# A change to a kernel

A Trainium2 kernel in Tile. Each change is traced through the code before it is run; then its result is given, and at the end why.

## The inputs

From the reference program:

~~~python
D_MODEL = 2048
BATCH = 1
SEQ = 256
DEPTH = 1
CTX_LEN = 256
GRID_W = 64
ATTN_HEADS = 8
ATTN_HEAD_DIM = 64
ATTN_VALUE_DIM = 2 * ATTN_HEAD_DIM
ATTN_WIDTH = ATTN_HEADS * ATTN_VALUE_DIM
QK_WIDTH = 2 * ATTN_HEADS * ATTN_HEAD_DIM
ROPE_THETA = 10000.0
Q_BLOCK = 128
POOL_WINDOWS = (2, 4, 8, 16)
POOL_GROUPS = len(POOL_WINDOWS)
POOL_WIDTH = D_MODEL // 2
POOL_GROUP_DIM = POOL_WIDTH // POOL_GROUPS
N_BRANCHES = 2
D_FF = 4 * D_MODEL
EPS = 1e-6
Q_OFF = 0
K_OFF = Q_OFF + QK_WIDTH
V_OFF = K_OFF + QK_WIDTH
P_OFF = V_OFF + ATTN_WIDTH
G_OFF = P_OFF + POOL_WIDTH
IN_WIDTH = G_OFF + N_BRANCHES * D_MODEL
kernel_name = "hybrid_diffattn_pool_dit_layer"
_drawn_inputs = setup_inputs
def setup_inputs(seed: int = 0) -> dict:
    key = jax.random.key(seed)
    ks = jax.random.split(key, 24)
    f32 = jnp.float32
    def nrm(k, shape, scale):
        return jax.random.normal(k, shape, f32) * scale
    return {
        "x": nrm(ks[0], (BATCH, SEQ, D_MODEL), 1.0),
        "c": nrm(ks[1], (BATCH, D_MODEL), 1.0),
        "ctx": nrm(ks[2], (BATCH, CTX_LEN, D_MODEL), 1.0),
        "c_ctx": nrm(ks[3], (D_MODEL,), 1.0),
        "w_mod": nrm(ks[4], (DEPTH, D_MODEL, 6 * D_MODEL), D_MODEL ** -0.5),
        "b_mod": nrm(ks[5], (DEPTH, 6 * D_MODEL), 0.02),
        "norm_attn_w": 1.0 + nrm(ks[6], (DEPTH, D_MODEL), 0.1),
        "w_in": nrm(ks[7], (DEPTH, D_MODEL, IN_WIDTH), D_MODEL ** -0.5),
        "q_norm_w": 1.0 + nrm(ks[8], (DEPTH, ATTN_HEAD_DIM), 0.1),
        "k_norm_w": 1.0 + nrm(ks[9], (DEPTH, ATTN_HEAD_DIM), 0.1),
        "lambda_q1": nrm(ks[10], (DEPTH, ATTN_HEAD_DIM), 0.1),
        "lambda_k1": nrm(ks[11], (DEPTH, ATTN_HEAD_DIM), 0.1),
        "lambda_q2": nrm(ks[12], (DEPTH, ATTN_HEAD_DIM), 0.1),
        "lambda_k2": nrm(ks[13], (DEPTH, ATTN_HEAD_DIM), 0.1),
        "subln_w": 1.0 + nrm(ks[14], (DEPTH, ATTN_VALUE_DIM), 0.1),
        "pool_w": nrm(ks[15], (DEPTH, POOL_GROUPS, POOL_GROUP_DIM, POOL_GROUP_DIM), POOL_GROUP_DIM ** -0.5),
        "pool_scale": 1.0 + nrm(ks[16], (DEPTH, POOL_WIDTH), 0.1),
        "w_a_up": nrm(ks[17], (DEPTH, ATTN_WIDTH, D_MODEL), ATTN_WIDTH ** -0.5),
        "w_b_up": nrm(ks[18], (DEPTH, POOL_WIDTH, D_MODEL), POOL_WIDTH ** -0.5),
        "w_o": nrm(ks[19], (DEPTH, D_MODEL, D_MODEL), D_MODEL ** -0.5),
        "norm_mlp_w": 1.0 + nrm(ks[20], (DEPTH, D_MODEL), 0.1),
        "w_ff1": nrm(ks[21], (DEPTH, D_MODEL, D_FF), D_MODEL ** -0.5),
        "w_ff2": nrm(ks[22], (DEPTH, D_FF, D_MODEL), D_FF ** -0.5),
    }
def setup_inputs(seed=0):
    import zlib
    import numpy as np
    out = dict(_drawn_inputs(seed))
    spreads = {}
    factors = {'q_norm_w': 4.508,
     'k_norm_w': 3.719,
     'lambda_q1': 200.0,
     'lambda_q2': 158.096,
     'lambda_k2': 8.0}
    for name, (base, spread) in spreads.items():
        noise = np.random.default_rng([zlib.crc32(name.encode()), seed]).standard_normal(out[name].shape)
        drawn = base * np.exp(spread * noise) if base else spread * noise
        out[name] = __import__('jax').numpy.asarray(drawn.astype(out[name].dtype))
    for name, factor in factors.items():
        out[name] = (out[name] * factor).astype(out[name].dtype)
    return out
~~~

## The kernel

This version passes the check below. Lines that stand in the diff are not repeated here, as marked.

~~~python
# ... lines 1 to 5 stand in the diff
from concourse import mybir
from concourse._compat import with_exitstack
F32 = mybir.dt.float32
F32R = mybir.dt.float32r
AF = mybir.ActivationFunctionType
ALU = mybir.AluOpType
AX = mybir.AxisListType
P = 128
D = 2048
KT = D // P
T = 256
NH = 8
EPS = 1e-6
LAM0 = 0.8 - 0.6 * math.exp(0.0)
SQ_MAX = 3.39e38
SUM_MAX = 3.385e38
WINDOWS = (2, 4, 8, 16)
PRM = {}
_o = 0
for _n, _w in (("ident", 128), ("c", 16), ("cc", 16), ("bsa", 16), ("bca", 16), ("nw", 16),
               ("pscale", 8), ("subln", 1), ("edge", 60)):
    PRM[_n] = (_o, _o + _w)
    _o += _w
PRM_W = _o
PRQ = {}
_o = 0
for _n, _w in (("cos", 128), ("sin", 128), ("wq", 64), ("wk", 64), ("lq1", 64), ("lk1", 64),
               ("lq2", 64), ("lk2", 64)):
    PRQ[_n] = (_o, _o + _w)
    _o += _w
PRQ_W = _o
@with_exitstack
def layer(ctx: ExitStack, tc, a, out):
    nc = tc.nc
    pool = ctx.enter_context(tc.tile_pool(name="sb", bufs=1))
    psum = ctx.enter_context(tc.tile_pool(name="ps", bufs=8, space=bass.MemoryType.PSUM))
    act, vec, pe, gp = nc.scalar, nc.vector, nc.tensor, nc.gpsimd
    def bank(name):
        return psum.tile([P, 512], F32, tag="ps", name=name)
    def work(name, shape=None, dt=F32):
        return pool.tile(shape or [P, 512], dt, tag="w2", name=name, bufs=7)
    def s16(name, shape, dt=F32):
        return pool.tile(shape, dt, tag="s16", name=name, bufs=7)
    def s8(name, shape, dt=F32):
        return pool.tile(shape, dt, tag="s8", name=name, bufs=2)
    def small(name, n):
        return pool.tile([P, n], F32, tag="sm", name=name, bufs=12)
    def pairtile(name):
# ... lines 54 to 74 stand in the diff
        vec.tensor_sub(lo, src, hi.bitcast(F32))
    def mm3(o, l_hi, l_lo, r_hi, r_lo, start, stop):
# ... lines 77 to 85 stand in the diff
        vec.scalar_tensor_tensor(t, y, -0.5, y, ALU.mult, ALU.mult)
        vec.tensor_mul(t, t, v)
        vec.scalar_tensor_tensor(y, t, 1.5, y, ALU.add, ALU.mult)
        return y
    prm = pool.tile([P, PRM_W], F32, tag="prm", name="prm")
    prq = s8("prq", [P, PRQ_W])
# ... lines 92 to 100 stand in the diff
        return prm[:, lo:hi]
    def pq(name):
        lo, hi = PRQ[name]
        return prq[:, lo:hi]
    ident = pr("ident")
    ones = pool.tile([P, P], F32, tag="ones", name="ones")
    vec.memset(ones, 1.0)
    ebias = pool.tile([P, 1], F32, tag="ebias", name="ebias")
# ... lines 109 to 115 stand in the diff
    vec.memset(cv.bitcast(F32), 0.0)
    silk = sil.rearrange("p a k -> p k a")
    act.copy(cv[:, :, 0:2], silk)
    vec.tensor_sub(cv[:, :, 2:4], silk, cv[:, :, 0:2].bitcast(F32))
    b1 = small("b1", 16)
    vec.tensor_scalar(b1, pr("bca"), 1.0, None, ALU.add)
    tabs = pool.tile([P, 4, 2, 64], F32, tag="tabs", name="tabs")
    wkt = pool.tile([P, 64], F32, tag="wkt", name="wkt")
    vec.tensor_copy(wkt, pq("wk"))
    for i, w in enumerate(("wq", "wk")):
        wv = pq(w)
        for t in range(2):
            vec.tensor_mul(tabs[:, 2 * i, t, :], pq("cos")[:, t * 64:t * 64 + 64], wv)
            so = tabs[:, 2 * i + 1, t, :].rearrange("p (a b f) -> p a b f", a=2, b=2)
            si = pq("sin")[:, t * 64:t * 64 + 64].rearrange("p (a b f) -> p a b f", a=2, b=2)
            wr = wv.rearrange("p (a b f) -> p a b f", a=2, b=2)
            for b in range(2):
                vec.tensor_mul(so[:, :, b, :], si[:, :, b, :], wr[:, :, 1 - b, :])
    lm = work("lm", [P, 2, 64])
    lam2 = small("lam2", 2)
    for i in range(2):
        vec.tensor_mul(lm[:, i, :], pq(f"lq{i + 1}"), pq(f"lk{i + 1}"))
    vec.reduce_sum(lam2, lm, axis=AX.X)
    act.activation(lam2, lam2, AF.Exp)
    nlam = pool.tile([P, 1], F32, tag="nlam", name="nlam")
    vec.tensor_sub(nlam, lam2[:, 1:2], lam2[:, 0:1])
# ... lines 142 to 180 stand in the diff
        ms = small("ms", 16)
        act.copy(ms, pt[:, 0:16])
        m3 = ms.rearrange("p (i c) -> p i c", c=4)
        col = small("col", 8)
        c3 = col.rearrange("p (i c) -> p i c", c=2)
        vec.tensor_add(c3, m3[:, :, 0:2], m3[:, :, 2:4])
        ks = slice(2 * j, 2 * j + 2)
        vec.tensor_add(c3[:, 0:2, :], c3[:, 0:2, :], b1[:, ks].unsqueeze(2).broadcast_to([P, 2, 2]))
# ... lines 189 to 194 stand in the diff
                                  ALU.mult, ALU.add)
            k8 = (2 * j) % 8
            ht = h[j // 4]
            split(ht[:, 0, k8:k8 + 2, :], ht[:, 1, k8:k8 + 2, :], hw)
    def tokens(nt):
        return [(hL, 0), (hL, 1), (hC, 0), (hC, 1)][:nt]
# ... lines 201 to 216 stand in the diff
        act.activation(sq, ps, AF.Square)
        ss = small("qss", 8)
        vec.reduce_sum(ss, sq.rearrange("p (h d) -> p h d", d=64), axis=AX.X)
        vec.tensor_scalar(ss, ss, 1.0 / 64, EPS, ALU.mult, ALU.add)
        r = rsq(ss, 8)
        r3 = raw.rearrange("p (h d) -> p h d", d=64)
        vec.tensor_mul(r3, r3, r.unsqueeze(2).broadcast_to([P, 8, 64]))
        m1 = work("qm1")
        m3 = m1.rearrange("p (h d) -> p h d", d=64)
        if tt < 2:
            vec.tensor_mul(m3, r3, tabs[:, tab, tt, :].unsqueeze(1).broadcast_to([P, 8, 64]))
            m2 = work("qm2")
            for ax in range(2):
                for b in range(2):
                    o = ax * 32 + b * 16
                    i = ax * 32 + (1 - b) * 16
                    vec.tensor_mul(m2.rearrange("p (h d) -> p h d", d=64)[:, :, o:o + 16], r3[:, :, i:i + 16],
                                   tabs[:, tab + 1, tt, o:o + 16].unsqueeze(1).broadcast_to([P, 8, 16]))
# ... lines 235 to 259 stand in the diff
        for name in ("ga", "cm", "sm", "gm"):
            if name == "ga":
                dst, off = ga_bc, 0
            elif name == "gm":
                mods["gm"] = s8("gm_bc", [P, D])
                dst, off = mods["gm"], 0
            else:
                if "sb" not in mods:
                    mods["sb"] = s16("sb", [P, 2, D])
                dst, off = (mods["sb"][:, 0, :], 0) if name == "cm" else (mods["sb"][:, 1, :], 0)
            for half in range(2):
                acc = pool.tile([P, 1024], F32, tag="macc", name="macc", bufs=2)
                gp.memset(acc, 0.0)
                nc.gpsimd.dma_start(acc[0:1, :], a["b_" + name][half])
                for k in range(KT):
                    raw = raw_chunk(a["w_" + name][half, k])
                    vec.scalar_tensor_tensor(acc, raw, sil[:, 0, k:k + 1], acc, ALU.mult, ALU.add)
                    yield
                for q in range(2):
                    ps = bank("late")
                    pe.matmul(ps, ones, acc[:, q * 512:q * 512 + 512], start=True, stop=True)
                    o = dst[:, half * 1024 + q * 512:half * 1024 + q * 512 + 512]
                    if name == "cm":
                        wr = work("nmw")
                        nc.gpsimd.dma_start(wr, a["nmw"][2 * half + q])
                        vec.scalar_tensor_tensor(o, ps, 1.0, wr, ALU.add, ALU.mult)
                    else:
                        act.copy(o, ps)
    late[0] = late_gen()
# ... lines 289 to 307 stand in the diff
    def scores(h, qt):
        pp, mx, sm = [], small("mx", 2), small("sm2", 2)
        bs = []
        for p in range(2):
            ps = bank("sc")
            sl = slice(64 * p, 64 * p + 64)
            pe.matmul(ps, qT[sl, h, qt * P:qt * P + P], kT[sl, h, :], start=True, stop=True)
            vec.reduce_max(mx[:, p:p + 1], ps, axis=AX.X)
            bs.append(ps)
        vec.tensor_scalar(mx, mx, -0.125, None, ALU.mult)
        for p in range(2):
            e = work("e")
            act.activation(e, bs[p], AF.Exp, bias=mx[:, p:p + 1], scale=0.125, accum_out=sm[:, p:p + 1])
            pp.append(e)
        r = small("rs", 2)
        vec.reciprocal(r, sm)
        vec.tensor_mul(r[:, 1:2], r[:, 1:2], nlam)
        vec.tensor_scalar(pp[1], pp[1], r[:, 1:2], None, ALU.mult)
        vec.scalar_tensor_tensor(pp[0], pp[0], r[:, 0:1], pp[1], ALU.mult, ALU.add)
        return pp[0]
    def a_transpose(h, qt, at):
        if qt == 0:
            aTs[h] = pool.tile([P, 4, T], F32, tag="aT", name="aT", bufs=2)
        pt = bank("aTp")
        for i in range(4):
            pe.transpose(pt[:, i * P:i * P + P], at[:, i * P:i * P + P], ident)
        act.copy(aTs[h][:, :, qt * P:qt * P + P], pt.rearrange("p (i t) -> p i t", t=P))
    def av(h):
        if h % 2 == 0:
            ob[h // 2] = bank("ob")
        ps = ob[h // 2]
        for kc in range(4):
            pe.matmul(ps[:, (h % 2) * T:(h % 2) * T + T], v[:, kc, h * P:h * P + P], aTs[h][:, kc, :],
                      start=(kc == 0), stop=(kc == 3))
        if h % 2 == 1:
            osb = work("osb")
            act.copy(osb, ps)
# ... lines 345 to 360 stand in the diff
        for u in units + [None]:
            cur = scores(*u) if u else None
            if prev is not None:
                (h, qt), at = prev
                a_transpose(h, qt, at)
# ... lines 366 to 390 stand in the diff
            s0 = 8 - w // 2
            n1 = w // 2 - 1
            e0 = PRM["edge"][0] + sum(x - 1 for x in WINDOWS[:g]) * 2
            for i in range(2):
                src, oth = work("za", [P, T + 16]), work("zb", [P, T + 16])
                gp.memset(src[:, 0:8], 0.0)
                gp.memset(src[:, T + 8:T + 16], 0.0)
                gp.tensor_copy(src[:, 8:T + 8], u[:, i, :])
                step, n = 1, T + 16
                while step < w:
                    n -= step
                    gp.tensor_add(oth[:, 0:n], src[:, 0:n], src[:, step:step + n])
                    src, oth = oth, src
                    step *= 2
                vec.tensor_mul(src[:, s0:s0 + w // 2], src[:, s0:s0 + w // 2], prm[:, e0:e0 + w // 2])
                if n1:
                    vec.tensor_mul(src[:, s0 + T - n1:s0 + T], src[:, s0 + T - n1:s0 + T],
                                   prm[:, e0 + w // 2:e0 + w // 2 + n1])
                vec.scalar_tensor_tensor(d[:, i * T:i * T + T], src[:, s0:s0 + T], 1.0 / w, u[:, i, :],
                                         ALU.mult, ALU.subtract)
# ... lines 411 to 505 stand in the diff
            vec.scalar_tensor_tensor(yt[:, t, fs], yt[:, t, fs], r2[:, t:t + 1], mods["sb"][:, 1, fs], ALU.mult, ALU.add)
            for kk in range(2):
                pe.transpose(pt[:, kk * T + t * P:kk * T + t * P + P],
                             yt[:, t, kp * T + kk * P:kp * T + kk * P + P], ident)
        k8 = (2 * kp) % 8
        ht = h2[kp // 4]
        split(ht[:, 0, k8:k8 + 2, :], ht[:, 1, k8:k8 + 2, :], pt.rearrange("p (a t) -> p a t", t=T))
    acc = s16("acc", [P, 2, D])
    acts = {}
# ... lines 515 to 521 stand in the diff
                mm3(o, hi[:, sl], lo[:, sl], act_slice(h2, k, 0), act_slice(h2, k, 1),
                    k == 0 and f % 2 == 0, k == KT - 1 and f % 2 == 1)
        at = pairtile("act")
        acts[b] = at
        for i in range(4):
            r = work("relu")
            act.activation(r, bs[i], AF.Relu)
            sq = work("rsq2")
            gp.tensor_mul(sq, r, r)
            split(at[:, 0, 2 * i:2 * i + 2, :], at[:, 1, 2 * i:2 * i + 2, :], sq.rearrange("p (a t) -> p a t", t=T))
    def ff2(b):
# ... lines 533 to 539 stand in the diff
                if b == 0:
                    act.copy(acc[:, t, gs], bs[t])
                elif b < 7:
                    vec.tensor_add(acc[:, t, gs], bs[t], acc[:, t, gs])
                else:
                    o = work("o")
                    vec.tensor_mul(o, bs[t], mods["gm"][:, gs])
                    vec.tensor_add(o, o, acc[:, t, gs])
                    nc.sync.dma_start(out[t * P:t * P + P, gs], o)
    ff1(0)
    for b in range(8):
        if b < 7:
            ff1(b + 1)
        else:
            for g in range(4):
                gs = slice(g * 512, g * 512 + 512)
                for t in range(2):
                    gp.tensor_mul(acc[:, t, gs], acc[:, t, gs], mods["gm"][:, gs])
                    gp.tensor_add(acc[:, t, gs], acc[:, t, gs], x1[:, t, gs])
        ff2(b)
def _xs(w):
    k, n = w.shape
    return w.reshape(k // 256, 2, P, n // 512, 512).transpose(3, 0, 2, 1, 4).reshape(n // 512, k // 256, P, 1024)
def _ws(w):
    k, n = w.shape
    return w.reshape(k // 1024, 8, P, n // P, P).transpose(3, 0, 2, 1, 4).reshape(n // P, k // 1024, P, 1024)
def _ko(w):
    k, n = w.shape
    return w.reshape(k // P, P, n // 1024, 1024).transpose(2, 0, 1, 3)
def _cols(v):
    return v.reshape(-1, P).T
def _layout(inp):
    f = {k: np.asarray(v) for k, v in inp.items()}
    m = {}
    def put(name, arr):
# ... lines 575 to 581 stand in the diff
        put("w_" + n, wm[:, chunk[n]].reshape(4, 4, P, 8, 256).transpose(3, 0, 2, 1, 4).reshape(8, 4, P, 1024))
    for n in ("ga", "cm", "sm", "gm"):
        put("w_" + n, _ko(wm[:, chunk[n]]))
        put("b_" + n, bm[chunk[n]].reshape(2, 1, 1024))
    put("nmw", np.broadcast_to(f["norm_mlp_w"][0].reshape(4, 1, 512), (4, P, 512)))
    wi = f["w_in"][0]
    put("w_q", _xs(wi[:, 0:1024]))
    put("w_k", _xs(wi[:, 1024:2048]))
    put("w_v", _xs(wi[:, 2048:3072]))
# ... lines 591 to 597 stand in the diff
    put("w_ff1", _ko(f["w_ff1"][0]))
    w2 = f["w_ff2"][0].reshape(8, 1024, D)
    put("w_ff2", np.stack([_xs(w2[b]) for b in range(8)]))
    edge = []
    t = np.arange(T)
    for w in WINDOWS:
        cnt = np.clip(t + w // 2, 0, T) - np.clip(t - w // 2, 0, T)
        e = np.float32(w) / cnt.astype(np.float32)
        ee = np.concatenate([e[:w // 2], e[T - (w // 2 - 1):] if w > 2 else e[:0]])
        edge.append(np.concatenate([ee, np.zeros(2 * (w - 1) - len(ee), np.float32)]))
    edge = np.concatenate(edge)
    pc = {"ident": np.eye(P, dtype=np.float32), "c": _cols(f["c"][0]), "cc": _cols(f["c_ctx"]),
          "bsa": _cols(bm[chunk["sa"]]), "bca": _cols(bm[chunk["ca"]]), "nw": _cols(f["norm_attn_w"][0]),
          "pscale": _cols(f["pool_scale"][0]), "subln": f["subln_w"][0][:, None],
          "edge": np.broadcast_to(edge, (P, len(edge)))}
    prm = np.zeros((P, PRM_W), np.float32)
    for n, v in pc.items():
        lo = PRM[n][0]
        prm[:, lo:lo + v.shape[1]] = v
    m["prm"] = prm
    inv = (np.float32(10000.0) ** (-np.arange(0, 32, 2, dtype=np.float32) / np.float32(32))).astype(np.float32)
    row = (t // 64).astype(np.float32)[:, None] * inv[None]
    col = (t % 64).astype(np.float32)[:, None] * inv[None]
    cos = np.concatenate([np.cos(row), np.cos(row), np.cos(col), np.cos(col)], 1)
    sin = np.concatenate([-np.sin(row), np.sin(row), -np.sin(col), np.sin(col)], 1)
    pc = {"cos": cos.reshape(2, P, 64).transpose(1, 0, 2).reshape(P, 128),
          "sin": sin.reshape(2, P, 64).transpose(1, 0, 2).reshape(P, 128),
          "wq": f["q_norm_w"], "wk": f["k_norm_w"], "lq1": f["lambda_q1"], "lk1": f["lambda_k1"],
          "lq2": f["lambda_q2"], "lk2": f["lambda_k2"]}
    prq = np.zeros((P, PRQ_W), np.float32)
    for n, v in pc.items():
        lo, hi = PRQ[n]
        prq[:, lo:hi] = np.broadcast_to(v, (P, hi - lo))
    m["prq"] = prq
    return m
def kernel(**inputs):
    import concourse.bacc as bacc
    from concourse.bass_utils import run_bass_kernel_spmd
    arrays = _layout(inputs)
    nc = bacc.Bacc("TRN2", target_bir_lowering=False, num_devices=1)
    aps = {n: nc.dram_tensor(f"in_{n}_dram", v.shape, mybir.dt.from_np(v.dtype), kind="ExternalInput").ap()
           for n, v in arrays.items()}
    out = nc.dram_tensor("out_0_dram", (T, D), F32, kind="ExternalOutput").ap()
    with tile.TileContext(nc) as tc:
        layer(tc, aps, out)
    r = run_bass_kernel_spmd(nc, [{f"in_{n}_dram": v for n, v in arrays.items()}], core_ids=[0])
    return r.results[0]["out_0_dram"].reshape(1, T, D)
~~~

## The check

Each version is built for the chip and then run in the instruction-level simulator with its race detector on. The run must end, and the outputs must be finite and agree with the reference within bounds. A version can fail by a data race, a semaphore race, a deadlock, NaN or inf, wrong values, a read of memory that it has not written, or a refusal by the build. The simulator fills memory that was never written with NaN and refuses most reads of bytes that still belong to an earlier tile. Tile gives a tile its slot at its first write; tiles of one tag take their slots in the order in which the code first writes them, while other ready work may be reordered; a deadlock over slots is found when the kernel is built.

## Change 1, to the kernel above

~~~diff
--- before.py
+++ after.py
@@ -1,5 +1,5 @@
 import math
-from contextlib import ExitStack
+from contextlib import ExitStack, nullcontext
 import numpy as np
 import concourse.bass as bass
 import concourse.tile as tile
@@ -54,21 +54,109 @@
         return s16(name, [P, 2, 8, T], F32R)
     late = [None]
     credit = [0.0]
-    def raw_chunk(src):
-        raw = pool.tile([P, 1024], F32, tag="raw", name="raw", bufs=5)
+    waiting = []
+    def later(n, fn):
+        waiting.append([n, fn])
+    def tick():
+        for w in waiting:
+            w[0] -= 1
+        while waiting:
+            due = [w for w in waiting if w[0] <= 0]
+            if not due:
+                break
+            waiting.remove(due[0])
+            due[0][1]()
+    def flush():
+        while waiting:
+            waiting.pop(0)[1]()
+    def raw_chunk(src, n=1024):
+        raw = pool.tile([P, n], F32, tag="raw", name="raw", bufs=5)
         nc.sync.dma_start(raw, src)
         return raw
-    def wchunk(src, rate=0.0):
-        raw = raw_chunk(src)
-        hi = pool.tile([P, 1024], F32R, tag="whi", name="whi", bufs=3)
-        lo = pool.tile([P, 1024], F32R, tag="wlo", name="wlo", bufs=3)
+    stream = []
+    def plan(name, *idx, rate=0.0):
+        stream.append(((name,) + idx, rate))
+    for m in range(9):
+        for i in range(8 if m < 8 else 0):
+            plan("w_ca" if i < 4 else "w_sa", m, i % 4)
+            if i == 0 and m > 1:
+                plan("w_q", 0, m - 2)
+            if i == 2 and m > 0:
+                plan("w_k", 0, m - 1)
+        if m == 0:
+            for i in range(4):
+                plan("cT", i)
+    for n, ch in (("w_q", 6), ("w_k", 7), ("w_q", 7)):
+        plan(n, 0, ch)
+    for n, g, rate in (("w_v", 0, 0.5), ("w_q", 1, 0.75), ("w_k", 1, 0.75), ("w_v", 1, 0.25)):
+        for ch in range(8):
+            plan(n, g, ch, rate=rate)
+    for g in range(4):
+        for i in range(4):
+            plan("w_p", 2 * g + i // 2, i % 2, rate=0.25)
+        if g > 0:
+            plan("pool_w", g - 1)
+    for fp in range(8):
+        for n in ("w_ga_in", "w_gb_in"):
+            for i in range(4):
+                plan(n, 2 * fp + i // 2, i % 2, rate=0.6)
+            if fp == 0 and n == "w_ga_in":
+                plan("pool_w", 3)
+        for n in ("w_b", "w_a"):
+            for i in range(2):
+                plan(n, 2 * fp + i, 0, rate=0.6)
+    for g in range(4):
+        for ch in range(8):
+            plan("w_o", g, ch, rate=0.6)
+            if g == 0:
+                plan("x", ch // 4, ch % 4)
+    for b in range(9):
+        for k in range(KT if b < 8 else 0):
+            plan("w_ff1", b, k, rate=0.25)
+        for g in range(4 if b > 0 else 0):
+            for ch in range(4):
+                plan("w_ff2", b - 1, g, ch, rate=0.25)
+    AHEAD = 2
+    x1s = []
+    def x1_tile():
+        if not x1s:
+            x1s.append(s16("x1", [P, 2, D]))
+        return x1s[0]
+    loaded = []
+    done = [0]
+    def load_next():
+        key, rate = stream[len(loaded)]
+        src = a[key[0]]
+        for i in key[1:]:
+            src = src[i]
+        if key[0] in ("cT", "x"):
+            dst = cT[:, 4 * key[1]:4 * key[1] + 4, :] if key[0] == "cT" else x1_tile()[:, key[1], key[2] * 512:key[2] * 512 + 512]
+            nc.sync.dma_start(dst, src)
+            loaded.append((key, None, None))
+            return
+        n = src.shape[-1]
+        raw = raw_chunk(src, n)
+        hi = pool.tile([P, n], F32R, tag="whi", name="whi", bufs=3)
+        lo = pool.tile([P, n], F32R, tag="wlo", name="wlo", bufs=3)
         act.copy(hi, raw)
         vec.tensor_sub(lo, raw, hi.bitcast(F32))
+        loaded.append((key, hi, lo))
         credit[0] += rate
         while credit[0] >= 1.0:
             credit[0] -= 1.0
             if late[0] is not None:
                 next(late[0], None)
+    def wchunk(*key):
+        while len(loaded) < min(done[0] + 1 + AHEAD, len(stream)) or loaded[done[0]][1] is None:
+            if loaded and done[0] < len(loaded) and loaded[done[0]][1] is None:
+                done[0] += 1
+                continue
+            load_next()
+        got, hi, lo = loaded[done[0]]
+        assert got == key, (got, key)
+        loaded[done[0]] = None
+        done[0] += 1
+        tick()
         return hi, lo
     def split(hi, lo, src):
         act.copy(hi, src)
@@ -77,9 +165,9 @@
         pe.matmul(o, l_hi, r_hi, start=start, stop=False)
         pe.matmul(o, l_hi, r_lo, start=False, stop=False)
         pe.matmul(o, l_lo, r_hi, start=False, stop=stop)
-    def rsq(v, n):
+    def rsq(v, n, tag=None):
         mk = (lambda nm: small(nm, n)) if n <= 16 else (lambda nm: work(nm, [P, n]))
-        y = mk("rq_y")
+        y = pool.tile([P, n], F32, tag=tag, name=tag, bufs=2) if tag else mk("rq_y")
         act.activation(y, v, AF.Ln, scale=2.0 ** -64)
         act.activation(y, y, AF.Exp, scale=-0.5, bias=ebias)
         t = mk("rq_t")
@@ -92,9 +180,8 @@
     nc.sync.dma_start(prm, a["prm"])
     xT = s16("xT", [P, KT, T])
     cT = s16("cT", [P, KT, T])
-    for dst, src in ((xT, a["xT"]), (cT, a["cT"])):
-        for i in range(4):
-            nc.sync.dma_start(dst[:, 4 * i:4 * i + 4, :], src[i])
+    for i in range(4):
+        nc.sync.dma_start(xT[:, 4 * i:4 * i + 4, :], a["xT"][i])
     nc.scalar.dma_start(prq, a["prq"])
     def pr(name):
         lo, hi = PRM[name]
@@ -109,7 +196,7 @@
     vec.memset(ebias, -32.0 * math.log(2.0))
     sg = small("sg", 32)
     act.activation(sg, prm[:, PRM["c"][0]:PRM["cc"][1]], AF.Sigmoid)
-    ls = nc.scalar.preload_act_table_set("natural_log_exp_and_others")
+    tc.keep_in_program_order(act.preload_act_table_set("natural_log_exp_and_others"))
     sil = pool.tile([P, 2, KT], F32, tag="sil", name="sil")
     vec.tensor_mul(sil.rearrange("p a k -> p (a k)"), sg, prm[:, PRM["c"][0]:PRM["cc"][1]])
     cv = s8("cv", [P, KT, P], F32R)
@@ -142,39 +229,25 @@
     vec.tensor_scalar(nlam, nlam, -LAM0, None, ALU.add)
     sub8 = pool.tile([P, 1], F32, tag="sub8", name="sub8")
     vec.tensor_scalar(sub8, pr("subln"), 1.0 - LAM0, None, ALU.mult)
-    for src in (xT, cT):
-        sb = bank("ssq")
-        for i in range(8):
-            sq = work("sq")
-            act.activation(sq, src[:, 2 * i:2 * i + 2, :].rearrange("p a t -> p (a t)"), AF.Square)
-            pe.matmul(sb, ones, sq, start=(i == 0), stop=(i == 7))
-        v = work("v", [P, T])
-        act.copy(v, sb[:, 0:T])
-        vec.tensor_add(v, v, sb[:, T:2 * T])
-        vec.tensor_scalar(v, v, 1.0 / D, EPS, ALU.mult, ALU.add)
-        r = rsq(v, T)
-        for i in range(8):
-            vec.tensor_mul(src[:, 2 * i:2 * i + 2, :], src[:, 2 * i:2 * i + 2, :],
-                           r.unsqueeze(1).broadcast_to([P, 2, T]))
     hL = [pairtile(f"hL{i}") for i in range(2)]
     hC = [pairtile(f"hC{i}") for i in range(2)]
     def act_slice(tiles, k, part):
         return tiles[k // 8][:, part, k % 8, :]
     def tok(tiles, k, part, t):
         return tiles[k // 8][:, part, k % 8, t * P:t * P + P]
-    def mod_step(j):
-        ps = bank("mod")
-        for s, w in enumerate(("w_ca", "w_sa")):
-            for ch in range(4):
-                hi, lo = wchunk(a[w][j, ch])
-                for kk in range(4):
-                    k = 4 * ch + kk
-                    sl = slice(kk * 256, kk * 256 + 256)
-                    o = ps[:, s * 256:s * 256 + 256]
-                    pe.matmul(o, cv[:, k, :], hi[:, sl], start=(k == 0), stop=False)
-                    pe.matmul(o, cv[:, k, :], lo[:, sl], start=False, stop=(k == 15))
+    def mod_chunk(m, i, ps):
+        hi, lo = wchunk("w_ca" if i < 4 else "w_sa", m, i % 4)
+        o = ps[:, i // 4 * 256:i // 4 * 256 + 256]
+        for kk in range(4):
+            k = 4 * (i % 4) + kk
+            sl = slice(kk * 256, kk * 256 + 256)
+            pe.matmul(o, cv[:, k, :], hi[:, sl], start=(k == 0), stop=False)
+            pe.matmul(o, cv[:, k, :], lo[:, sl], start=False, stop=(k == 15))
+    def mod_rows(ps):
         rows = work("rows", [4, 512])
         act.copy(rows, ps[0:4, :])
+        return rows
+    def mod_columns(j, rows, rC):
         pt = bank("modT")
         for i in range(4):
             pe.transpose(pt[:, 4 * i:4 * i + 4], rows[:, i * P:i * P + P], ident[0:4, 0:4])
@@ -189,6 +262,8 @@
         vec.tensor_mul(c3[:, 0:2, :], c3[:, 0:2, :], pr("nw")[:, ks].unsqueeze(2).broadcast_to([P, 2, 2]))
         vec.tensor_add(c3[:, 2:4, :], c3[:, 2:4, :], pr("bsa")[:, ks].unsqueeze(2).broadcast_to([P, 2, 2]))
         for t, (src, h) in enumerate(((xT, hL), (cT, hC))):
+            if t == 1:
+                normalize(cT, rC, j)
             hw = work("hw", [P, 2, T])
             for kk in range(2):
                 vec.tensor_scalar(hw[:, kk, :], src[:, 2 * j + kk, :], c3[:, kk, t:t + 1], c3[:, 2 + kk, t:t + 1],
@@ -201,16 +276,16 @@
     def xmm(banks, toks, k, hi, lo, sl, first, last):
         for ps, (h, t) in zip(banks, toks):
             mm3(ps, tok(h, k, 0, t), tok(h, k, 1, t), hi[:, sl], lo[:, sl], first, last)
-    def xstat(w, banks, toks, nk=8, rate=0.0):
+    def xstat(w, banks, toks, nk=8):
         for ch in range(nk):
-            hi, lo = wchunk(w[ch], rate)
+            hi, lo = wchunk(*w, ch)
             for kk in range(2):
                 k = 2 * ch + kk
                 xmm(banks, toks, k, hi, lo, slice(kk * 512, kk * 512 + 512), k == 0, k == 2 * nk - 1)
-            yield
+            yield len(banks)
     qT = s8("qT", [P, NH, T])
     kT = s16("kT", [P, NH, 2 * T])
-    def qk_evac(ps, tt, g, dest, tab):
+    def qk_evac(ps, tt, g, dest, tab, wait):
         raw = work("qraw")
         act.copy(raw, ps)
         sq = work("qsq")
@@ -235,25 +310,74 @@
             gp.tensor_add(m1, m1, m2)
         else:
             vec.tensor_mul(m3, r3, wkt.unsqueeze(1).broadcast_to([P, 8, 64]))
-        pt = bank("qkT")
-        for i in range(4):
-            pe.transpose(pt[:, i * P:i * P + P], m1[:, i * P:i * P + P], ident)
-        act.copy(dest[:, 4 * g:4 * g + 4, tt * P:tt * P + P], pt.rearrange("p (i t) -> p i t", t=P))
-    kb = [bank(f"k0_{t}") for t in range(4)]
-    qb = [bank(f"q0_{t}") for t in range(2)]
-    mod_step(0)
-    for j in range(8):
-        if j < 7:
-            mod_step(j + 1)
-        for w, bs in ((a["w_k"][0], kb), (a["w_q"][0], qb)):
-            hi, lo = wchunk(w[j])
-            for kk in range(2):
-                k = 2 * j + kk
-                xmm(bs, tokens(len(bs)), k, hi, lo, slice(kk * 512, kk * 512 + 512), k == 0, k == KT - 1)
+        def turn():
+            pt = bank("qkT")
+            for i in range(4):
+                pe.transpose(pt[:, i * P:i * P + P], m1[:, i * P:i * P + P], ident)
+            act.copy(dest[:, 4 * g:4 * g + 4, tt * P:tt * P + P], pt.rearrange("p (i t) -> p i t", t=P))
+        later(wait, turn)
+    def norm_rows(src):
+        sb = bank("ssq")
+        for i in range(8):
+            sq = work("sq")
+            act.activation(sq, src[:, 2 * i:2 * i + 2, :].rearrange("p a t -> p (a t)"), AF.Square)
+            pe.matmul(sb, ones, sq, start=(i == 0), stop=(i == 7))
+        v = work("v", [P, T])
+        act.copy(v, sb[:, 0:T])
+        vec.tensor_add(v, v, sb[:, T:2 * T])
+        vec.tensor_scalar(v, v, 1.0 / D, EPS, ALU.mult, ALU.add)
+        return rsq(v, T, "aT")
+    def normalize(src, r, i):
+        vec.tensor_mul(src[:, 2 * i:2 * i + 2, :], src[:, 2 * i:2 * i + 2, :], r.unsqueeze(1).broadcast_to([P, 2, T]))
+    rL = norm_rows(xT)
+    for i in range(8):
+        normalize(xT, rL, i)
+    ps = bank("mod")
+    for i in range(8):
+        mod_chunk(0, i, ps)
+    rows = mod_rows(ps)
+    while len(loaded) < 12:
+        load_next()
+    rC = norm_rows(cT)
+    def first_group(w, bs, j):
+        hi, lo = wchunk(w, 0, j)
+        for kk in range(2):
+            k = 2 * j + kk
+            for t, at in enumerate(tokens(len(bs))):
+                xmm([bs[t]], [at], k, hi, lo, slice(kk * 512, kk * 512 + 512), k == 0, k == KT - 1)
+                yield
+    def steps(g, n):
+        for _ in range(n):
+            next(g)
+    kb, qb = [], []
+    for m in range(1, 8):
+        ps = bank("mod")
+        for i in range(8):
+            mod_chunk(m, i, ps)
+            if i == 0:
+                if m == 2:
+                    qb = [bank(f"q0_{t}") for t in range(2)]
+                if m > 1:
+                    gq = first_group("w_q", qb, m - 2)
+                    steps(gq, 2)
+                mod_columns(m - 1, rows, rC)
+            elif i == 1:
+                if m > 1:
+                    steps(gq, 2)
+            else:
+                if i == 2:
+                    kb = kb or [bank(f"k0_{t}") for t in range(4)]
+                    gk = first_group("w_k", kb, m - 1)
+                steps(gk, 1 if i < 6 else 2)
+        rows = mod_rows(ps)
+    mod_columns(7, rows, rC)
+    steps(first_group("w_q", qb, 6), 4)
+    steps(first_group("w_k", kb, 7), 8)
+    steps(first_group("w_q", qb, 7), 4)
     for t in range(4):
-        qk_evac(kb[t], t, 0, kT, 2)
+        qk_evac(kb[t], t, 0, kT, 2, 2 + t)
     for t in range(2):
-        qk_evac(qb[t], t, 0, qT, 0)
+        qk_evac(qb[t], t, 0, qT, 0, 6 + t)
     ga_bc = s8("ga_bc", [P, D])
     mods = {}
     def late_gen():
@@ -289,19 +413,20 @@
     v = s16("v", [P, 4, 1024])
     def v_group(g):
         bs = [bank(f"v{g}_{t}") for t in range(4)]
-        yield from xstat(a["w_v"][g], bs, tokens(4), rate=1.0)
+        yield from xstat(("w_v", g), bs, tokens(4))
         for t in range(4):
             act.copy(v[:, t, g * 512:g * 512 + 512], bs[t])
     def k_group(g):
         bs = [bank(f"k{g}_{t}") for t in range(4)]
-        yield from xstat(a["w_k"][g], bs, tokens(4), rate=1.0)
+        yield from xstat(("w_k", g), bs, tokens(4))
         for t in range(4):
-            qk_evac(bs[t], t, g, kT, 2)
+            qk_evac(bs[t], t, g, kT, 2, 3 + 2 * t)
     def q_group(g):
         bs = [bank(f"q{g}_{t}") for t in range(2)]
-        yield from xstat(a["w_q"][g], bs, tokens(2), rate=0.5)
+        for _ in xstat(("w_q", g), bs, tokens(2)):
+            yield 0
         for t in range(2):
-            qk_evac(bs[t], t, g, qT, 0)
+            qk_evac(bs[t], t, g, qT, 0, 2 + t)
     oT = pairtile("oT")
     aTs = {}
     ob = {}
@@ -345,16 +470,18 @@
             sq = work("osq")
             act.activation(sq, ps, AF.Square)
             vec.tensor_scalar(sq, sq, SQ_MAX, None, ALU.min)
-            sp = bank("osum")
-            pe.matmul(sp, ones, sq, start=True, stop=True)
-            vv = work("ov")
-            vec.tensor_scalar(vv, sp, SUM_MAX, 1.0 / P, ALU.min, ALU.mult)
-            vec.tensor_scalar(vv, vv, EPS, None, ALU.add)
-            r = rsq(vv, 512)
-            vec.scalar_tensor_tensor(r, sp, SUM_MAX, r, ALU.is_lt, ALU.mult)
-            vec.scalar_tensor_tensor(osb, osb, sub8, r, ALU.mult, ALU.mult)
-            o2 = osb.rearrange("p (a t) -> p a t", t=T)
-            split(oT[:, 0, h - 1:h + 1, :], oT[:, 1, h - 1:h + 1, :], o2)
+            def norm():
+                sp = bank("osum")
+                pe.matmul(sp, ones, sq, start=True, stop=True)
+                vv = work("ov")
+                vec.tensor_scalar(vv, sp, SUM_MAX, 1.0 / P, ALU.min, ALU.mult)
+                vec.tensor_scalar(vv, vv, EPS, None, ALU.add)
+                r = rsq(vv, 512)
+                vec.scalar_tensor_tensor(r, sp, SUM_MAX, r, ALU.is_lt, ALU.mult)
+                vec.scalar_tensor_tensor(osb, osb, sub8, r, ALU.mult, ALU.mult)
+                o2 = osb.rearrange("p (a t) -> p a t", t=T)
+                split(oT[:, 0, h - 1:h + 1, :], oT[:, 1, h - 1:h + 1, :], o2)
+            later(4, norm)
     def attention(h0, h1):
         units = [(h, qt) for h in range(h0, h1) for qt in range(2)]
         prev = None
@@ -366,25 +493,27 @@
                 if qt == 1 and h > h0:
                     av(h - 1)
             if u is None:
+                yield
                 av(h1 - 1)
             prev = (u, cur)
             yield
     ybh = [None]
+    diff = []
     def pooling():
         yb = pairtile("yb")
         ybh[0] = yb
-        pw = [None, None]
+        diff.clear()
         for g, w in enumerate(WINDOWS):
             ps = bank("pin")
             for i in range(2):
                 for kc in range(2):
-                    hi, lo = wchunk(a["w_p"][2 * g + i, kc], 0.5)
+                    hi, lo = wchunk("w_p", 2 * g + i, kc)
                     for kk in range(8):
                         k = 8 * kc + kk
                         sl = slice(kk * P, kk * P + P)
                         mm3(ps[:, i * T:i * T + T], hi[:, sl], lo[:, sl], act_slice(hL, k, 0), act_slice(hL, k, 1),
                             k == 0, k == KT - 1)
-                    yield
+                    yield 2
             u = work("u", [P, 2, T])
             act.copy(u, ps.rearrange("p (a t) -> p a t", t=T))
             d = work("d")
@@ -411,95 +540,98 @@
             dh = work("dh", [P, 512], F32R)
             dl = work("dl", [P, 512], F32R)
             split(dh, dl, d)
-            if g % 2 == 0:
-                pw[0], pw[1] = wchunk(a["pool_w"][g // 2], 0.5)
-            pd = bank("pd")
-            for i in range(2):
-                for k in range(2):
-                    sl = slice((g % 2) * 512 + k * T + i * P, (g % 2) * 512 + k * T + i * P + P)
-                    mm3(pd[:, i * T:i * T + T], pw[0][:, sl], pw[1][:, sl], dh[:, k * T:k * T + T],
-                        dl[:, k * T:k * T + T], k == 0, k == 1)
-            y = work("py", [P, 2, T])
-            for i in range(2):
-                act.activation(y[:, i, :], pd[:, i * T:i * T + T], AF.Copy, scale=pr("pscale")[:, 2 * g + i:2 * g + i + 1])
-            split(yb[:, 0, 2 * g:2 * g + 2, :], yb[:, 1, 2 * g:2 * g + 2, :], y)
+            if g > 0:
+                pool_out(g - 1, *diff[g - 1])
+            diff.append((dh, dl))
+    def pool_out(g, dh, dl):
+        wh, wl = wchunk("pool_w", g)
+        pd = bank("pd")
+        for i in range(2):
+            for k in range(2):
+                sl = slice(k * T + i * P, k * T + i * P + P)
+                mm3(pd[:, i * T:i * T + T], wh[:, sl], wl[:, sl], dh[:, k * T:k * T + T],
+                    dl[:, k * T:k * T + T], k == 0, k == 1)
+        y = work("py", [P, 2, T])
+        for i in range(2):
+            act.activation(y[:, i, :], pd[:, i * T:i * T + T], AF.Copy, scale=pr("pscale")[:, 2 * g + i:2 * g + i + 1])
+        split(ybh[0][:, 0, 2 * g:2 * g + 2, :], ybh[0][:, 1, 2 * g:2 * g + 2, :], y)
     mix = []
-    def wstat(ps, w, f, nkc, tiles, rate):
+    def wstat(ps, w, f, nkc, tiles):
         for i in range(2):
             for kc in range(nkc):
-                hi, lo = wchunk(w[f + i, kc], rate)
+                hi, lo = wchunk(w, f + i, kc)
                 for kk in range(8):
                     k = 8 * kc + kk
                     sl = slice(kk * P, kk * P + P)
                     mm3(ps[:, i * T:i * T + T], hi[:, sl], lo[:, sl], act_slice(tiles, k, 0), act_slice(tiles, k, 1),
                         k == 0, k == 8 * nkc - 1)
-                yield
+                yield 2
     def gates():
         for fp in range(8):
             if fp % 4 == 0:
                 mix.append(pairtile(f"mix{fp // 4}"))
             part = []
-            for gname, wname in (("w_ga_in", "w_a"), ("w_gb_in", "w_b")):
+            for gname in ("w_ga_in", "w_gb_in"):
                 pg = bank("pg")
-                yield from wstat(pg, a[gname], 2 * fp, 2, hL, 0.5)
+                yield from wstat(pg, gname, 2 * fp, 2, hL)
                 sgm = work("sgm")
                 act.activation(sgm, pg, AF.Sigmoid)
+                part.append(sgm)
+                if fp == 0 and gname == "w_ga_in":
+                    pool_out(3, *diff[3])
+            for i, wname in ((1, "w_b"), (0, "w_a")):
                 py = bank("pyy")
-                yield from wstat(py, a[wname], 2 * fp, 1, [oT] if wname == "w_a" else [ybh[0]], 0.5)
-                vec.tensor_mul(sgm, sgm, py)
-                part.append(sgm)
+                yield from wstat(py, wname, 2 * fp, 1, [oT] if wname == "w_a" else [ybh[0]])
+                vec.tensor_mul(part[i], part[i], py)
             vec.tensor_add(part[0], part[0], part[1])
             k8 = (2 * fp) % 8
             m = mix[fp // 4]
             split(m[:, 0, k8:k8 + 2, :], m[:, 1, k8:k8 + 2, :], part[0].rearrange("p (a t) -> p a t", t=T))
-    def run(bulk, side=None, every=1):
-        n = 0
-        for _ in bulk:
-            n += 1
-            if side is not None and n % every == 0:
+    def run(bulk, side, every):
+        n = -every
+        for w in bulk:
+            n += w
+            while n >= every:
+                n -= every
                 next(side, None)
-        if side is not None:
-            for _ in side:
-                pass
     def chain(*gens):
         for g in gens:
             yield from g
-    run(v_group(0))
-    run(chain(k_group(1), q_group(1), v_group(1)), attention(0, 4), 3)
-    run(pooling(), attention(4, 8), 1)
-    run(gates())
-    act_ln = nc.scalar.preload_act_table_set("natural_log_exp_and_others")
-    x1 = s16("x1", [P, 2, D])
-    for t in range(2):
-        nc.gpsimd.dma_start(x1[:, t, :], a["x"][t])
+    run(v_group(0), iter(()), 1)
+    run(chain(q_group(1), k_group(1), v_group(1), pooling(), gates()), attention(0, 8), 6)
+    flush()
+    tc.keep_in_program_order(act.preload_act_table_set("natural_log_exp_and_others"))
+    x1 = x1_tile()
     ssq = small("ssq8", 8)
     yt = s16("yt", [P, 2, D])
     for g in range(4):
         bs = [bank(f"wo{t}") for t in range(2)]
         for ch in range(8):
-            hi, lo = wchunk(a["w_o"][g, ch], 0.5)
+            hi, lo = wchunk("w_o", g, ch)
             for kk in range(2):
                 k = 2 * ch + kk
                 xmm(bs, [(mix, 0), (mix, 1)], k, hi, lo, slice(kk * 512, kk * 512 + 512), k == 0, k == KT - 1)
         gs = slice(g * 512, g * 512 + 512)
+        if g == 3:
+            while "gm" not in mods:
+                next(late[0])
+        with (tc.high_priority(2000) if g == 3 else nullcontext()):
+            tmp = [work("xtmp") for t in range(2)]
+            for t in range(2):
+                vec.tensor_mul(tmp[t], bs[t], ga_bc[:, gs])
+            for t in range(2):
+                vec.tensor_add(x1[:, t, gs], tmp[t], x1[:, t, gs])
+                sq = work("x1sq")
+                act.activation(sq, x1[:, t, gs], AF.Square, accum_out=ssq[:, 4 * t + g:4 * t + g + 1])
+            if g == 3:
+                rv = small("rv", 2)
+                vec.reduce_sum(rv, ssq.rearrange("p (t g) -> p t g", g=4), axis=AX.X)
+                vec.tensor_scalar(rv, rv, 1.0 / D, EPS, ALU.mult, ALU.add)
+                r2 = rsq(rv, 2)
         for t in range(2):
-            tmp = work("xtmp")
-            vec.tensor_mul(tmp, bs[t], ga_bc[:, gs])
-            vec.tensor_add(x1[:, t, gs], tmp, x1[:, t, gs])
-            sq = work("x1sq")
-            act.activation(sq, x1[:, t, gs], AF.Square, accum_out=ssq[:, 4 * t + g:4 * t + g + 1])
-    while "gm" not in mods:
-        next(late[0])
-    for g in range(4):
-        gs = slice(g * 512, g * 512 + 512)
-        for t in range(2):
-            gp.tensor_mul(yt[:, t, gs], x1[:, t, gs], mods["sb"][:, 0, gs])
-    rv = small("rv", 2)
-    vec.reduce_sum(rv, ssq.rearrange("p (t g) -> p t g", g=4), axis=AX.X)
-    vec.tensor_scalar(rv, rv, 1.0 / D, EPS, ALU.mult, ALU.add)
-    r2 = rsq(rv, 2)
+            vec.tensor_mul(yt[:, t, gs], x1[:, t, gs], mods["sb"][:, 0, gs])
     h2 = [pairtile(f"h2_{i}") for i in range(2)]
-    for kp in range(8):
+    def hidden2(kp):
         fs = slice(kp * T, kp * T + T)
         pt = bank("h2T")
         for t in range(2):
@@ -515,7 +647,11 @@
     def ff1(b):
         bs = [bank(f"f1_{i}") for i in range(4)]
         for k in range(KT):
-            hi, lo = wchunk(a["w_ff1"][b, k], 0.5)
+            if b == 0 and k % 2 == 0:
+                for kp in ((0, 1) if k == 0 else (k // 2 + 1,)):
+                    if kp < 8:
+                        hidden2(kp)
+            hi, lo = wchunk("w_ff1", b, k)
             for f in range(8):
                 sl = slice(f * P, f * P + P)
                 o = bs[f // 2][:, (f % 2) * T:(f % 2) * T + T]
@@ -533,7 +669,7 @@
         at = [acts[b]]
         for g in range(4):
             bs = [bank(f"f2_{t}") for t in range(2)]
-            for _ in xstat(a["w_ff2"][b, g], bs, [(at, 0), (at, 1)], nk=4, rate=0.5):
+            for _ in xstat(("w_ff2", b, g), bs, [(at, 0), (at, 1)], nk=4):
                 pass
             gs = slice(g * 512, g * 512 + 512)
             for t in range(2):
@@ -575,7 +711,7 @@
         m[name] = np.ascontiguousarray(arr)
     for n, s in (("xT", "x"), ("cT", "ctx")):
         put(n, f[s][0].T.reshape(4, 4, P, T).transpose(0, 2, 1, 3))
-    put("x", f["x"][0].reshape(2, P, D))
+    put("x", f["x"][0].reshape(2, P, 4, 512).transpose(0, 2, 1, 3))
     wm, bm = f["w_mod"][0], f["b_mod"][0]
     chunk = {n: slice(i * D, (i + 1) * D) for i, n in enumerate(("sa", "ca", "ga", "sm", "cm", "gm"))}
     for n in ("ca", "sa"):
@@ -591,7 +727,7 @@
     put("w_p", _ws(wi[:, 3072:4096]))
     put("w_ga_in", _ws(wi[:, 4096:6144]))
     put("w_gb_in", _ws(wi[:, 6144:8192]))
-    put("pool_w", f["pool_w"][0].reshape(2, 2, 2, P, T).transpose(0, 3, 1, 2, 4).reshape(2, P, 1024))
+    put("pool_w", f["pool_w"][0].reshape(4, 2, P, T).transpose(0, 2, 1, 3).reshape(4, P, 512))
     put("w_a", _ws(f["w_a_up"][0]))
     put("w_b", _ws(f["w_b_up"][0]))
     put("w_o", _xs(f["w_o"][0]))
~~~

### Trace

1. Hunks, in order.
 - Imports: `nullcontext` added.
 - Weight feed: `later`/`tick`/`flush`, a `stream` list, `load_next` and `wchunk(*key)`; tags raw/whi/wlo keep 5/3/3 buffers, x and cT loads join the stream.
 - `rsq`: optional tag "aT" with bufs=2.
 - Prologue: cT loads moved; activation table preload pinned.
 - `mod_step` is split into `mod_chunk`, `mod_rows`, `mod_columns`; `normalize(cT, ...)` becomes per column pair.
 - `qk_evac`: transposes and the write of `dest` move into `turn`, queued by `later(wait, turn)`.
 - First group: k/q matmuls interleaved with mod chunks.
 - k/q/v groups: `xstat` yields `len(banks)`; q yields 0; k waits `3 + 2 * t`.
 - `av`: output normalization moves into `norm`, queued by `later(4, norm)`.
 - Attention, pooling, gates: one `run(..., attention(0, 8), 6)`; `pool_out` runs late; gate order is ga, gb, b, a.
 - x1, yt and hidden2 reordered; host layouts for x and pool_w change.

2. Does the stream order match the calls? The prologue asks for chunk 0 of mod m, then w_q m-2 for m>1, chunks 1 and 2, then w_k m-1. The plan places w_q after i=0 and w_k after i=2, the same. The tail is w_q 6, w_k 7, w_q 7 in both. Then v0, q1, k1, v1 match the runs; pool_w g-1 follows group g's w_p; pool_w 3 follows the first ga of fp 0. The `assert got == key` holds on these paths.

3. Do the look-ahead tiles exceed their buffers? `AHEAD = 2` gives done+3 loaded, so whi/wlo hold the current chunk and two more: 3, where a chunk's matmuls all come before the next fetch; `first_group` holds its pair across later fetches. The `while len(loaded) < 12` loop covers 8 mod chunks and 4 cT entries, which leave no hi/lo pending. cT is thus filled before `norm_rows(cT)` reads it. In the same way x1 is first written at the fetch for w_a 15 of fp 7, after the last hL matmul of fp 7. That closes the stream's own slots outside `first_group`.

4. Tag "aT" receives rL and rC, each [P, 256], then aTs tiles of [P, 4, 256]; two buffers. rC's last read is in `mod_columns(7, ...)`, ahead of the attention. No overlap in program order.

5. Does each deferred transpose come before its reader? The run feeds attention from W, the sum of yields. With `n = -every` and every = 6:
 - `q_group(1)` yields 0 eight times: no attention step.
 - k yields 4 eight times. n goes -2, 2, 6→0 (step 1), 4, 8→2 (step 2), 6→0 (step 3), 4, 8→2 (step 4).
 - v chunk 1: 6→0 (step 5). Chunk 2: 4. Chunk 3: 8→2 (step 6). Chunk 4: 6→0 (step 7). Chunk 5: 4. Chunk 6: 8→2 (step 8). Chunk 7: 6→0 (step 9).
 Step s issues `scores` on unit s-1. Units are two per head, so step 9 is unit 8, which is head 4, qt 0.

6. Head 4 belongs to group 1. `scores` reads `kT[sl, h, :]`, all 512 columns of head 4. Those are written only by `act.copy(dest[:, 4 * g:4 * g + 4, tt * P:tt * P + P], ...)` inside `turn`, with g=1. The four turns are queued when `k_group` resumes after its eighth yield, with waits 3, 5, 7, 9. The only decrement is `tick()` in `wchunk`, once per fetched key; `load_next` and the late generator do not call it. After v chunk 7, seven ticks have passed: waits 3, 5 and 7 have run, and wait 9 stands at 2. Its turn would be issued at pooling's first chunk. So at step 9 `kT[:, 4:8, 384:512]` has no writer earlier in the code.

7. Could another line have written those columns, or could Tile put the later copy first? The prologue's turns use g=0, heads 0 to 3. No memset of kT is printed. Tile derives dependencies from the traced order, so a write traced after a read is a write-after-read edge and stays behind the read. kT is the seventh s16 tile (xT, cT, hL0, hL1, hC0, hC1, kT) in a tag of 7, so its slot is fresh memory: bytes never written. q turns have waits 2 and 3 and k supplies eight ticks, so qT group 1 is complete; only the last k block is missing. The matmul for head 4, p=0 reads it on every schedule.

8. The second deferral: does `norm` for heads 6 and 7 precede the gates' read of oT? Step 17 takes the `None` unit, step 18 issues `av(7)`, which queues `later(4, norm)`. Step s falls at W = 6(s+1), so step 18 falls at W = 114. k, v and pooling give 32 + 32 + 32 = 96; gates yield 2 per chunk, so 114 is after gate chunk 9, the first w_b chunk. Ticks then: chunk 10 (1), chunk 11 (2), chunk 12 (3), fp 1's first chunk (4). But chunk 11 is w_a of fp 0, whose matmuls use `act_slice([oT], k, ...)` for k = 0..7. Heads 6 and 7 of oT are not yet split into place. A second read before its write, later than the first.

9. The v operand: `av(4)` is issued at step 13, W = 84, in pooling, after `v_group(1)` has copied its banks at W = 64. Head 4's v is present. yb: `pool_out(3)` runs after the first ga of fp 0, ahead of w_b. Both are in order.

10. Remaining places. `xtmp` and `x1sq` in tag w2 are short-lived. The host layout for x, [2, 4, P, 512], matches `a["x"][ch // 4][ch % 4]` into 512-column blocks. pool_w as [4, P, 512] matches slices `k * T + i * P`. `yt` multiplication moves to VectorE with SBUF operands, which is legal. Engine reads of PSUM are by ScalarE and VectorE only, as the Trainium skill's page "PSUM — Partial Sum Buffer" requires.

11. Weighing: the kT read for head 4 comes first and is certain, since the order is fixed by the counts 7 and 9; the oT read follows. No semaphore can mend either, because the writers are traced after the readers. The unwritten columns would carry NaN if the run went on, but the first event is the read itself. The forecast is a read of memory never written.

Verdict before the run: it reads memory that it has not written, or goes out of bounds (chance of passing: 5 in 100).

### Result

The version read memory that it had not written, or went out of bounds.

~~~text
RuntimeError: Attempt to read data for sbuf tensor kT_117 (id: 27) accessed memory that's partially uninitialized
~~~

## Trying a fix

Steps 5 and 6 found it: the message's kT_117 is kT, partly unwritten because the turn with wait 9 follows the head 4 scores after seven ticks. Waits of 1 + 2 * t supply it. Step 8's oT slip needs a norm wait of at most 2.

~~~diff
--- before.py
+++ after.py
@@ -421,5 +421,5 @@
         yield from xstat(("w_k", g), bs, tokens(4))
         for t in range(4):
-            qk_evac(bs[t], t, g, kT, 2, 3 + 2 * t)
+            qk_evac(bs[t], t, g, kT, 2, 1 + 2 * t)
     def q_group(g):
         bs = [bank(f"q{g}_{t}") for t in range(2)]
@@ -482,5 +482,5 @@
                 o2 = osb.rearrange("p (a t) -> p a t", t=T)
                 split(oT[:, 0, h - 1:h + 1, :], oT[:, 1, h - 1:h + 1, :], o2)
-            later(4, norm)
+            later(2, norm)
     def attention(h0, h1):
         units = [(h, qt) for h in range(h0, h1) for qt in range(2)]
~~~

The k turns now come at ticks 1, 3, 5 and 7, the last before v chunk 7 yields to head 4. The last norm is traced at the second tick, ahead of the first w_a matmuls. The risk is tag w2: a norm can need all 7 slots beside dh, dl and the scores tile, as before. Holding times only shrink, so a new deadlock is unlikely; a further hidden fault weighs more. Chance of passing: 86 in 100.

The patched version passed the check.

The run confirms that with both hunks no unwritten memory is read and the values agree; it was not on a chip. The patch cures the fault by placing the writes earlier in the code, and keeps the deferral. It gives up two fetches of distance on every k transpose of group 1 and every `norm`. No run tested `later(2, norm)` alone, so the oT fault rests on the count; a `flush()` ahead of the first `w_a` matmuls could also serve there.

## Why change 1 failed

The rule is that a read must follow its write in code order; it comes from the code and the message. The passing kernel transposed inside `qk_evac` at once and started `attention(4, 8)` after `k_group(1)` had ended, so no count stood between write and read. On a chip the read would precede its write as well, so head 4, qt 0 would be computed from whatever those columns held; that was not run.

The trace in hindsight. Steps 5 and 6 decided it, and both hold on a recount.

Step 7's fresh slot is supported by "partially uninitialized"; its write-after-read edge follows from Tile taking dependencies in code order, which the message does not test by itself.

Step 8's second fault recounts correctly, but no run reached it, because the kT read stopped the version first. In the patched version step 18 stays at gate chunk 9, and `later(2, norm)` comes due in the fetch of chunk 11, before that chunk's matmuls read oT; a wait of 3 would come due at chunk 12, too late.

To carry over. When a write is deferred by a count of fetches and its reader is issued by a count of yields, run both counters to the first reader of each deferred block. Here the last k block of group 1 was missing at the first head of that group.
